# A change to a kernel

A Trainium2 kernel in raw Bass. Each change is traced through the code before it is run; then its result is given, and at the end why.

## The inputs

From the reference program:

~~~python
D_MODEL = 1024
BATCH = 1
SEQ = 256
DEPTH = 2
N_MIXERS = 2
N_A = (DEPTH + 1) // 2
N_B = DEPTH // 2
LRU_WIDTH = D_MODEL
N_LRU_BLOCKS = 4
LRU_BLOCK = LRU_WIDTH // N_LRU_BLOCKS
CONV_WIDTH = 4
LRU_C = 8.0
A_MIN = 0.9
A_MAX = 0.999
HEAD_DIM = 64
N_HEADS = D_MODEL // HEAD_DIM
Q_BLOCK = 128
D_FF = int(math.ceil(8 * D_MODEL / 3 / 256)) * 256
RMS_EPS = 1e-6
DEPTH_2 = 1
MOBA_HEADS = 8
MOBA_HEAD_DIM = 64
MOBA_BLOCK = 256
MOBA_TOPK = 3
MOBA_Q_CHUNK = 64
DIFF_HEADS = 4
DIFF_HEAD_DIM = 64
ATTN_Q_BLOCK = 128
ROPE_THETA = 10000.0
N_GROUPS = 4
EXPERTS_PER_GROUP = 8
N_EXPERTS = N_GROUPS * EXPERTS_PER_GROUP
EXPERT_TOPK = 2
D_EXPERT = 512
NORM_EPS = 1e-6
NEG_INF = -1e30
MOBA_WIDTH = MOBA_HEADS * MOBA_HEAD_DIM
DIFF_QK_WIDTH = DIFF_HEADS * 2 * DIFF_HEAD_DIM
DIFF_V_WIDTH = DIFF_HEADS * 2 * DIFF_HEAD_DIM
_SEGMENTS = (MOBA_WIDTH, MOBA_WIDTH, MOBA_WIDTH, DIFF_QK_WIDTH, DIFF_QK_WIDTH, DIFF_V_WIDTH, D_MODEL, D_MODEL)
IN_WIDTH = sum(_SEGMENTS)
def setup_inputs(seed=0):
    out = dict(first_inputs(seed))
    for name, value in second_inputs(seed + 1).items():
        if name != "x":
            out[name + "_2"] = value
    return out
def setup_inputs(seed=0):
    import zlib
    import numpy as np
    out = dict(_drawn_inputs(seed))
    spreads = {}
    factors = {'lru_gate_b': 8.0,
     'b_ada_2': 3.224,
     'norm1_g_2': 8.0,
     'lambda_q1_2': 8.0,
     'lambda_k1_2': 8.0,
     'lambda_k2_2': 8.0,
     'diff_subln_g_2': 8.0,
     'norm2_g_2': 5.242,
     'b_group_2': 7.684,
     'b_expert_2': 8.0,
     'final_g_2': 2.949}
    for name, (base, spread) in spreads.items():
        noise = np.random.default_rng([zlib.crc32(name.encode()), seed]).standard_normal(out[name].shape)
        drawn = base * np.exp(spread * noise) if base else spread * noise
        out[name] = jnp.asarray(drawn.astype(out[name].dtype))
    for name, factor in factors.items():
        out[name] = (out[name] * factor).astype(out[name].dtype)
    return out
~~~

## The kernel

This version passes the check below. Parts that the changes do not touch are left out, as marked.

~~~python
from contextlib import ExitStack
import numpy as np
import concourse.bass as bass
from concourse import mybir
F32 = mybir.dt.float32
F32R = mybir.dt.float32r
BF16 = mybir.dt.bfloat16
I32 = mybir.dt.int32
ALU = mybir.AluOpType
ACT = mybir.ActivationFunctionType
AX_X = mybir.AxisListType.X
P = 128
SEQ = 256
D = 1024
KC = D // P
TC = SEQ // P
# ... lines 17 to 20 left out
HD = 64
N_EXP, N_GRP, GRP = 32, 4, 8
D_EXP = 512
EC = D_EXP // P
SLOTS = 2 * SEQ
SC = SLOTS // P
WIN = 64
SLOT_PAD = SLOTS + WIN
EPS = 1e-6
SCALE = HD ** -0.5
NEG = -1e30
LAM_INIT = 0.2
HALF = KC // 2
C_ID, C_AFTER, C_BEFORE, C_ONES, C_ROT, C_STICK, C_NEG = 0, 128, 256, 384, 512, 640, 1024
# ... lines 35 to 40 stand in the diff
         + ["q0", "q1", "k0", "k1", "v0", "v1", "wo0", "wo1"] + [f"ffn1_{i}" for i in range(FFN_STEPS)]
         + ["qm", "km", "vm", "qd", "kd", "vd", "gm0", "gm1", "gd0", "gd1", "pm", "pd", "out0", "out1"])
RING = [n for n in UNITS if not n.startswith("ffn")]
PLACES = 3
UNIT = 4096
FFN_UNIT = 6144
MATRIX = 4096
# ... lines 48 to 50 left out
EXP_LN_TABLE = 6
# ... lines 52 to 63 left out
             "gm0": "gm1", "gm1": "gm3", "gd0": "gd1", "gd1": "gd3", "pm": "ym3", "pd": "yd3"}
def summed_by(name):
    return SUMMED.index(name) + 1
# ... lines 67 to 73 stand in the diff
        def sem(name):
            return ctx.enter_context(nc.semaphore(name))
        with nc.sbuf_tensor("parts", [P, 3 * MATRIX], F32R) as parts:
            pass
# ... lines 78 to 80 left out
        xT = sb("xT", [P, KC, SEQ])
        with nc.sbuf_tensor("big_parts", [P, 2048 + 9728], F32R) as big_parts:
            pass
        with nc.sbuf_tensor("big_half", [P, 2 * (2048 + 9728)], BF16) as big_half:
            pass
# ... lines 86 to 97 stand in the diff
        before = cst[:, C_BEFORE:C_BEFORE + P]
        ones = cst[:, C_ONES:C_ONES + P]
        rot = cst[:, C_ROT:C_ROT + P]
        not_before = cst[:, C_STICK:C_STICK + P]
        minus_ones = cst[:, C_STICK + P:C_STICK + 2 * P]
        negm = cst[:, C_NEG:C_NEG + 384]
        iota8 = cst[:, C_IOTA:C_IOTA + GRP]
        row_no = cst[:, C_ROW:C_ROW + 1]
        def flat(lo, n):
            return big[:, lo:lo + n]
        def fm(lo, k=KC):
            return flat(lo, k * SEQ).rearrange("p (k t) -> p k t", k=k)
        hT = fm(0)
        WORK = 2048
# ... lines 112 to 134 left out
        TMP = WORK + 8192
        rope = flat(TMP, 512)
        rope_t = flat(TMP + 512, 512)
        rope_u = flat(TMP + 1024, 512)
        ada_place = [wbuf[:, at:at + UNIT].rearrange("p (j f) -> p j f", j=ADA_GROUP) for at in (2 * MATRIX, 3 * MATRIX + FFN_UNIT)]
        c_row = wbuf[:, 6 * MATRIX - D:6 * MATRIX]
# ... lines 141 to 147 stand in the diff
        spread = flat(10752, 1024).rearrange("p (j t) -> p j t", j=2)
        slot_bc, weight_bc = flat(9728, 512), flat(10240, 512)
        diag_g = flat(10752, KC * P).rearrange("p (k j) -> p k j", k=KC)
        xw = [flat(2048 + i * KC * WIN, KC * WIN).rearrange("p (k s) -> p k s", k=KC) for i in range(EXPERT_SLOTS)]
        xw_more = flat(3584, KC * WIN).rearrange("p (k s) -> p k s", k=KC)
        silE, hidE = flat(4096, 256), flat(4352, 256)
        hidT = flat(4608, 2 * P).rearrange("p (j s) -> p j s", j=2)
        yE = [flat(512 * q, 512) for q in range(2)]
        comb = [flat(1024 + 256 * q, SEQ) for q in range(2)]
# ... lines 157 to 163 stand in the diff
        a_loaded = [sem(f"a_loaded{i}") for i in range(3)]
        fi_loaded = [sem(f"fi_loaded{i}") for i in range(2)]
        fo_loaded = [sem(f"fo_loaded{i}") for i in range(2)]
        unit_summed = sem("unit_summed")
        ada_loaded = [sem(f"ada_loaded{i}") for i in range(2)]
        ada_used = sem("ada_used")
        gates_in = sem("gates_in")
        const_in, cols_in, x_in, rope_in, route_in = (sem(n) for n in ("const_in", "cols_in", "x_in", "rope_in", "route_in"))
        slotno_in = sem("slotno_in")
        lam_in = sem("lam_in")
        tile_done = sem("tile_done")
        evac = [sem(f"evac{b}") for b in range(4)]
        ones_ready, c_in, silu_c = sem("ones_ready"), sem("c_in"), sem("silu_c")
        x_ready = sem("x_ready")
        sq_done, sum_done, ms_done, root_done = (sem(n) for n in ("sq_done", "sum_done", "ms_done", "root_done"))
        h_part, h_ready = sem("h_part"), sem("h_ready")
        dve_ch, act_ch = sem("dve_ch"), sem("act_ch")
        sp8_ready = sem("sp8_ready")
        conv_done, tanh_done, tanh_kept, mult_done, gelu_done, y_done = (
            sem(n) for n in ("conv_done", "tanh_done", "tanh_kept", "mult_done", "gelu_done", "y_done"))
        ffn_g, ffn_gu, ffn_silu, ffn_hid, ffn_hid_hi, ffn_hid_lo = (
            sem(n) for n in ("ffn_g", "ffn_gu", "ffn_silu", "ffn_hid", "ffn_hid_hi", "ffn_hid_lo"))
        fh_hi, fh_lo, fg_hi, fg_lo, fu_hi, fu_lo, fd_hi, fd_lo = (
            sem(n) for n in ("fh_hi", "fh_lo", "fg_hi", "fg_lo", "fu_hi", "fu_lo", "fd_hi", "fd_lo"))
        mask_ready_half = sem("mask_ready_half")
        z_done, soft_done, sp_done, suf_done, w_done, o_done, o_evac = (
            sem(n) for n in ("z_done", "soft_done", "sp_done", "suf_done", "w_done", "o_done", "o_evac"))
        mod_ready = sem("mod_ready")
        roped = sem("roped")
        s_done, s_max, p_exp, p_norm, t_done, pt_evac, av_done, av_evac = (
            sem(n) for n in ("s_done", "s_max", "p_exp", "p_norm", "t_done", "pt_evac", "av_done", "av_evac"))
# ... lines 195 to 200 stand in the diff
            sem(n) for n in ("htok_pe", "htok_ev", "pick_ready", "spread_ready", "gather_pe", "gather_ev", "spread_pe", "spread_ev"))
        info_ready = sem("info_ready")
        gu_loaded = [sem(f"gu_loaded{i}") for i in range(EXPERT_SLOTS)]
        d_loaded = [sem(f"d_loaded{i}") for i in range(EXPERT_SLOTS)]
        def steps(name):
            return [sem(f"{name}_first"), sem(f"{name}_more")]
# ... lines 207 to 213 stand in the diff
        def unit_view(name):
            at = RING.index(name) % PLACES * UNIT
            v = ring_a[:, at:at + UNIT]
# ... lines 217 to 278 left out
        def window(start, w):
            at = nc.s_assert_within(start + w * WIN, 0, SLOTS, skip_runtime_bounds_check_because="w * WIN is less than the expert's slots, which end by SLOTS, or w is 0")
# ... lines 281 to 293 left out
        def _(sp):
            sp.dma_start(xT[:], a["x"].rearrange("p (k t) -> p k t", k=KC)).then_inc(x_in, 16)
            def load_unit(name):
# ... lines 297 to 300 left out
                dst = unit_view(name)
# ... lines 302 to 370 left out
            sp.wait_ge(stored, 16 * TC)
        @block.gpsimd
        def _(pool):
            wait_used(pool, f"ffn0_{FFN_STEPS - 1}")
            pool.dma_start(c_row, a["c_2"].to_broadcast([P, D])).then_inc(c_in, 16)
            for u in range(ADA_UNITS):
# ... lines 377 to 386 stand in the diff
                start = start_of(pool, e)
                n_more, before_more = more_windows(pool, e)
                with pool.If(n_more > 0), pool.Fori(0, n_more) as w:
                    nc.gpsimd.tensor_copy(xw_more, xs[:, :, window(start, w + 1)]).then_inc(xw_ready[1], 1)
                    pool.wait_ge(more_done, before_more + w + 1)
                pool.wait_ge(gu_done[0], e + 1)
                nc.gpsimd.tensor_copy(xw[s], xs[:, :, window(start, 0)]).then_inc(xw_ready[0], 1)
# ... lines 394 to 398 left out
            pool.wait_ge(spread_ev, 2)
            for k in range(KC):
                ins = nc.gpsimd.tensor_scalar(diag_g[:, k], ident, col(R_FIN + k, 1), None, ALU.mult)
            ins.then_inc(diag_ready, 1)
        @block.scalar
        def _(act):
            n_chain = [0]
            def link(ins):
                n_chain[0] += 1
                ins.then_inc(act_ch, 1)
                act.wait_ge(act_ch, n_chain[0])
            def norm_square(n):
                for b in range(4):
                    if n:
                        act.wait_ge(x_ready, 4 * (n - 1) + b + 1)
                    elif b == 0:
                        act.wait_ge(x_in, 16)
                    nc.scalar.activation((hT if n else square_0)[:, 2 * b:2 * b + 2], xT[:, 2 * b:2 * b + 2], ACT.Square).then_inc(sq_done, 1)
            def norm_root(n):
                act.wait_ge(ms_done, n + 1)
                nc.scalar.activation(rstd[:], rstd[:], ACT.Sqrt).then_inc(root_done, 1)
            def norm_shift(n, shift):
                for k in range(KC):
                    act.wait_ge(h_part, KC * (n - 3) + k + 1)
                    nc.scalar.activation(hT[:, k], hT[:, k], ACT.Identity, bias=ada[:, shift + k:shift + k + 1]).then_inc(h_ready, 1)
# ... lines 424 to 453 left out
            for n in range(4):
                for g in range(2):
                    name = f"gate{n}_{g}"
                    wait_tile(act, name)
                    for d in range(2):
                        m = 2 * n + d
                        dst = (rg, ib)[g][:, m]
# ... lines 461 to 467 left out
                hf = n // 2
# ... lines 469 to 560 left out
            act.wait_ge(mod_ready, 4)
            nc.scalar.activation(small[:, 300:302], small[:, 298:300], ACT.Exp).then_inc(mod_ready, 1)
            def expo(s):
# ... lines 564 to 566 left out
                nc.scalar.activation(p[:, 128:384], p[:, 128:384], ACT.Exp, bias=small[:, m + 1:m + 2],
                                     accum_out=small[:, t + 1:t + 2]).then_inc(p_exp, 1)
            def pt_copy(u):
# ... lines 570 to 572 left out
                nc.scalar.activation(ptb[u % 2], ps[:, 6, 0:384], ACT.Copy).then_inc(pt_evac, 1)
            def av_copy(u):
                act.wait_ge(av_done, u + 1)
                dst = qm[:, u // 2] if u < 8 else qd[:, u - 8]
                nc.scalar.activation(dst, ps[:, 7, 0:256], ACT.Copy).then_inc(av_evac, 1)
            def gate(name, dst):
                wait_tile(act, name)
                nc.scalar.activation(dst, bank(name), ACT.Sigmoid).then_inc(evac_sem(name), 1)
# ... lines 581 to 592 left out
                if u >= 8 or u % 2 == 1:
                    av_copy(u)
            act.wait_ge(av_evac, 8)
# ... lines 596 to 604 stand in the diff
                                           bias=small[:, 96 + c:97 + c], accum_out=small[:, 110 + c:111 + c])
# ... lines 606 to 621 stand in the diff
                nc.scalar.activation(silE, ps[:, 0, 0:256], ACT.Silu).then_inc(silu_done[q], 1)
                act.wait_ge(down_done[q], count + 1)
                nc.scalar.activation(yE[q], ps[:, 2, :], ACT.Copy).then_inc(y_ev[q], 1)
            nc.scalar.activation(small[:, 388:389], ones[:, 0:1], ACT.Silu)
            nc.scalar.nop().then_inc(y_ev[0], 1)
# ... lines 627 to 637 left out
            for c in range(TC):
                act.wait_ge(fin_pe, 2 * c + 1)
                nc.scalar.activation(otok[:, c, 0:512], ps[:, 2 * c, :], ACT.Identity, scale=small[:, 392 + c:393 + c]).then_inc(fin_ev[c], 1)
        @block.vector
        def _(dve):
            n_chain = [0]
            def link(ins):
                n_chain[0] += 1
                ins.then_inc(dve_ch, 1)
                dve.wait_ge(dve_ch, n_chain[0])
            def norm_scale(n, gains, done=h_part, after=lambda k: None):
                dst = xT if done is x_ready else hT
                dve.wait_ge(sum_done, n + 1)
                nc.vector.tensor_scalar(rstd[:], ps[:, SUM_BANK[n], 0:SEQ], 1.0 / D, EPS, ALU.mult, ALU.add).then_inc(ms_done, 1)
                dve.wait_ge(root_done, n + 1)
                link(nc.vector.reciprocal(rstd[:], rstd[:]))
                for k in range(KC):
                    ins = nc.vector.scalar_tensor_tensor(out=dst[:, k], in0=xT[:, k], scalar=gains(k), in1=rstd[:], op0=ALU.mult, op1=ALU.mult)
                    if done is not x_ready or k % 2 == 1:
                        ins.then_inc(done, 1)
                    after(k)
# ... lines 659 to 680 left out
            def subtract(lo, whole, hi, hi_sem, count, done):
# ... lines 682 to 793 left out
            def ada_product(u, j):
                w, at = ada_place[u % 2][:, j], ADA_GROUP * u + j
# ... lines 796 to 899 left out
            link(nc.vector.tensor_scalar(flat(0, 1024), ps[:, 4:6, :].rearrange("p b n -> p (b n)"), 1.0 / P, EPS, ALU.mult, ALU.add))
            nc.vector.nop().then_inc(oms_done, 1)
            dve.wait_ge(oroot_done, 1)
            link(nc.vector.reciprocal(flat(0, 1024), flat(0, 1024)))
# ... lines 904 to 914 stand in the diff
                wait_evac(dve, f"ym{i}")
                g2 = gd[:, 2 * i:2 * i + 2]
                nc.vector.tensor_tensor(g2, bank(f"yd{i}").rearrange("p (k t) -> p k t", k=2), g2, ALU.mult).then_inc(evac_sem(f"yd{i}"), 1)
                wait_evac(dve, f"yd{i}")
                nc.vector.tensor_tensor(gm[:, 2 * i:2 * i + 2], gm[:, 2 * i:2 * i + 2], g2, ALU.add).then_inc(merged_ready, 1)
            def gated_residual(at, bank0):
                for k in range(KC):
                    ins = nc.vector.scalar_tensor_tensor(out=xT[:, k], in0=ps[:, bank0 + k // 2, (k % 2) * 256:(k % 2 + 1) * 256],
                                                         scalar=ada[:, at + k:at + k + 1], in1=xT[:, k], op0=ALU.mult, op1=ALU.add)
                    if k % 2 == 1:
# ... lines 925 to 995 stand in the diff
            link(V.tensor_tensor_scan(sm(128, 32), cst[:, C_ONES:C_ONES + 32], sm(96, 32), 0.0, ALU.mult, ALU.add))
            link(V.tensor_tensor(sm(128, 32), sm(128, 32), sm(96, 32), ALU.subtract))
# ... lines 998 to 1014 stand in the diff
                dve.wait_ge(silu_done[q], count + 1)
                V.tensor_tensor(hidE, silE, ps[:, 0, 256:512], ALU.mult).then_inc(hid_done[q], 1)
# ... lines 1017 to 1021 left out
                ins.then_inc(comb_ready[q], 1)
                dve.wait_ge(comb_ready[q], 2 * count + (1 if q else 2))
                V.tensor_tensor(comb[q], comb[q], comb_t[q], ALU.add).then_inc(comb_ready[q], 1)
# ... lines 1025 to 1033 left out
            V.tensor_scalar(small[:, 390:392], ps[:, 0, 0:TC], 1.0 / D, EPS, ALU.mult, ALU.add).then_inc(fin_ms, 1)
# ... lines 1035 to 1041 left out
        def _(pe):
            mm = nc.tensor.matmul
            def norm_sums(n):
                for k in range(KC):
                    if k % 2 == 0:
                        pe.wait_ge(sq_done, 4 * n + k // 2 + 1)
                    ins = mm(ps[:, SUM_BANK[n], 0:SEQ], ones, (hT if n else square_0)[:, k], start=(k == 0), stop=(k == KC - 1))
                ins.then_inc(sum_done, 1)
# ... lines 1050 to 1054 left out
            def wait_rows(i, k):
                pe.wait_ge(h_ready, KC * i + k + 1)
# ... lines 1057 to 1157 left out
            def scores(c):
# ... lines 1159 to 1164 left out
                for lo, hi, ks, q0 in ((0, 256, 0, 0), (256, 384, P, P)):
                    for h in range(2):
                        rows = slice(h * HD, (h + 1) * HD)
# ... lines 1168 to 1219 left out
            def softmax_scores(s):
                q, k = (qm, km) if s < 8 else (qd, kd)
                c, lo = (s % 8) // 2, (s % 2) * HD
# ... lines 1223 to 1246 left out
            for u in range(12):
# ... lines 1248 to 1273 left out
                mm(b[:, 128:256], v1, pt[:, 256:384], start=False, stop=True, skip_group_check=True).then_inc(av_done, 1)
            pe.wait_ge(osq_done, 1)
            for i in range(4):
                ins = mm(ps[:, 4 + i // 2, (i % 2) * 256:(i % 2 + 1) * 256], ones, fm(0, 4)[:, i], start=True, stop=True)
            ins.then_inc(osum_done, 1)
# ... lines 1279 to 1284 stand in the diff
                product_pair(f"yd{i}", unit_view("pd"), 2 * i, 4, qd)
            for u in range(2):
                wait_unit(pe, f"out{u}")
# ... lines 1288 to 1323 stand in the diff
            def combine(q, start=False, stop=False):
                for j in range(HALF):
                    for h in range(2):
                        at = HALF * h + j
                        ins = mm(ps[:, 4 + at // 2, (at % 2) * SEQ:(at % 2 + 1) * SEQ], yE[q][h * WIN:(h + 1) * WIN, j * P:(j + 1) * P], comb[q][h * WIN:(h + 1) * WIN, :],
                                 start=(start and at % 2 == 0), stop=stop, skip_group_check=True)
                return ins
            def pe_window(q, count, s, loads, between):
# ... lines 1332 to 1334 left out
                for k in range(KC):
                    for h in range(2):
                        at = ps[h * WIN:(h + 1) * WIN, 0, :].rearrange("p (m f) -> p m f", m=2)
# ... lines 1338 to 1351 left out
            def expert(e, s, loads):
                def combine_previous():
                    pe.wait_ge(y_ev[0], e + 1)
                    pe.wait_ge(comb_ready[0], 2 * e + 1)
                    combine(0)
                n_more, before_more = more_windows(pe, e)
                with pe.If(n_more > 0), pe.Fori(0, n_more) as w:
                    pe.wait_ge(y_ev[0], e + 1)
                    pe_window(1, before_more + w, s, loads, lambda: None)
                    pe.wait_ge(y_ev[1], before_more + w + 1)
                    pe.wait_ge(comb_ready[1], 2 * (before_more + w) + 2)
# ... lines 1363 to 1370 stand in the diff
            for e in range(N_EXP - N_EXP % EXPERT_SLOTS, N_EXP):
                expert(e, e % EXPERT_SLOTS, e // EXPERT_SLOTS + 1)
            pe.wait_ge(y_ev[0], N_EXP + 1)
            pe.wait_ge(comb_ready[0], 2 * N_EXP + 1)
# ... lines 1375 to 1381 stand in the diff
            pe.wait_ge(diag_ready, 1)
            pe.wait_ge(fin_ms, 1)
            for c in range(TC):
# ... lines 1385 to 1413 left out
_INS = ["x", "mix_norm", "ffn_norm", "final_norm", "lru_w_in", "lru_b_in", "lru_conv_w", "lru_conv_b", "lru_gate_w", "lru_gate_b",
# ... lines 1415 to 1418 left out
_ROWS_A = ["mix_norm", "ffn_norm", "lru_b_in", "lru_conv_w", "lru_conv_b", "lru_gate_b", "lru_lambda", "lru_b_out", "final_norm"]
_ROWS_B = ["norm1_g_2", "norm2_g_2", "final_g_2", "b_ada_2", "diff_subln_g_2"]
_ROUTE = ["w_group_2", "w_expert_2"]
_ROW_VALUES = ["b_group_2", "b_expert_2", "lambda_q1_2", "lambda_k1_2", "lambda_q2_2", "lambda_k2_2"]
def kernel(**inputs):
# ... lines 1424 to 1426 left out
    arrays, aps = {}, {}
    given = {name: np.ascontiguousarray(inputs[name]) for name in _INS if name not in _ROWS_A + _ROWS_B + _ROUTE + _ROW_VALUES}
    given["columns"] = np.ascontiguousarray(np.concatenate([np.asarray(inputs[name]).reshape(-1, P) for name in _ROWS_A + _ROWS_B]).T)
    given["x"] = np.ascontiguousarray(np.asarray(inputs["x"])[0].T.reshape(KC, P, SEQ).transpose(1, 0, 2).reshape(P, KC * SEQ))
# ... lines 1431 to 1443 stand in the diff
~~~

## The check

Each version is built for the chip and then run in the instruction-level simulator with its race detector on. The run must end, and the outputs must be finite and agree with the reference within bounds. A version can fail by a data race, a semaphore race, a deadlock, NaN or inf, wrong values, a read of memory that it has not written, or a refusal by the build. The simulator fills memory that was never written with NaN and refuses most reads of bytes that still belong to an earlier tile.

## Change 1, to the kernel above

~~~diff
--- before.py
+++ after.py
@@ -35,6 +35,7 @@
 C_IOTA = 1408
 C_ROW = C_IOTA + GRP
 N_CONST = C_ROW + 1
+N_ROUTE = N_GRP + N_EXP
 R_MIX, R_FFN, R_BIN, R_CW, R_CB, R_GB, R_LAM, R_BOUT, R_FIN1, N_ROWS_A = 0, 16, 32, 48, 80, 88, 104, 112, 120, 128
 R_N1, R_N2, R_FIN, R_ADA, R_SUB, N_ROWS_B = 0, 8, 16, 24, 72, 73
 UNITS = (["rec0", "rec1", "gates", "gb0", "gb1", "lo0", "lo1"] + [f"ffn0_{i}" for i in range(FFN_STEPS)]
@@ -67,7 +68,7 @@
 ADA_UNITS = 12
 ADA_GROUP = 4
 ADA_EARLY = 10
-def program(nc, a, out):
+def program(nc, a, mod_dram, out):
     with ExitStack() as ctx:
         def sb(name, shape, dt=F32):
             return ctx.enter_context(nc.sbuf_tensor(name, shape, dt))
@@ -86,12 +87,17 @@
         big = sb("big", [P, 2048 + 9728])
         cst = sb("cst", [P, N_CONST])
         cols = sb("cols", [P, N_ROWS_A + N_ROWS_B])
+        with nc.sbuf_tensor("rstd_half", [P, 2 * SEQ], BF16) as count_half:
+            pass
         rstd = sb("rstd", [P, SEQ])
         ada = sb("ada", [P, 48])
         gain = sb("gain", [P, 2, KC])
         small = sb("small", [P, 400])
         bias36 = sb("bias36", [P, N_GRP + N_EXP])
         info = sb("info", [1, 3 * N_EXP], I32)
+        turned_mod = small[:, 256:272]
+        both_parts = small[:, 324:324 + N_ROUTE]
+        before_half, ones_half, mask_half = count_half[:, 0:P], count_half[:, P:2 * P], count_half[:, 2 * P:2 * P + 2 * N_EXP]
         ps = ctx.enter_context(nc.psum_tensor("ps", [P, 8, 512], F32))
         ident = cst[:, C_ID:C_ID + P]
         after = cst[:, C_AFTER:C_AFTER + P]
@@ -141,7 +147,10 @@
         pbuf = [flat(TMP + 384 * i, 384) for i in range(2)]
         ptb = [flat(TMP + 768 + 384 * i, 384) for i in range(2)]
         h2tok = flat(2048, 2048).rearrange("p (c f) -> p c f", c=TC)
-        pick = flat(4096, 1024).rearrange("p (c s) -> p c s", c=TC)
+        h2_part = [big_parts[:, lo:lo + 2048].rearrange("p (c f) -> p c f", c=TC) for lo in (0, 2048)]
+        pick = big_parts[:, 4096:5120].rearrange("p (c s) -> p c s", c=TC)
+        part_logits = flat(9728, SEQ)
+        zero_half = big_half[:, 2 * 10752:2 * 10752 + 512]
         slot_no = flat(5120, SLOTS)
         pick_t = flat(5632, SLOTS)
         xs = flat(5120, KC * SLOT_PAD).rearrange("p (k s) -> p k s", k=KC)
@@ -157,7 +166,7 @@
         comb_t = [flat(1536 + 256 * q, SEQ) for q in range(2)]
         row_slot, row_slot_t = flat(4864, SEQ // WIN * N_EXP), flat(1536, SEQ // WIN * N_EXP)
         otok = flat(2048, 2048).rearrange("p (c f) -> p c f", c=TC)
-        w_route = flat(WORK + 9728 - KC * 36, KC * 36).rearrange("p (k n) -> p k n", k=KC)
+        w_route, route_t = (flat(TMP + 512 * i, KC * WIN).rearrange("p (k n) -> p k n", k=KC) for i in range(2))
         def col(row, table=0):
             i = row + (N_ROWS_A if table else 0)
             return cols[:, i:i + 1]
@@ -195,6 +204,9 @@
         osq_done, osum_done, oms_done, oroot_done, on_ready = (
             sem(n) for n in ("osq_done", "osum_done", "oms_done", "oroot_done", "on_ready"))
         merged_ready = sem("merged_ready")
+        mod_stored, mod_turned, route_sum, route_shift = (sem(n) for n in ("mod_stored", "mod_turned", "route_sum", "route_shift"))
+        part_done, part_ev, row_sq, half_ms, row_rstd, logit_read, zero_ready, h2_hi, h2_lo = (
+            sem(n) for n in ("part_done", "part_ev", "row_sq", "half_ms", "row_rstd", "logit_read", "zero_ready", "h2_hi", "h2_lo"))
         logit_done, gexp_done, gmax_done, e2_done, m2_ready, mask_ready, pos_done = (
             sem(n) for n in ("logit_done", "gexp_done", "gmax_done", "e2_done", "m2_ready", "mask_ready", "pos_done"))
         htok_pe, htok_ev, pick_ready, spread_ready, gather_pe, gather_ev, spread_pe, spread_ev = (
@@ -207,7 +219,7 @@
         xw_ready, gu_done, silu_done, hid_done, hidT_pe, hidT_ev, down_done, y_ev, comb_ready = (
             steps(n) for n in ("xw_ready", "gu_done", "silu_done", "hid_done", "hidT_pe", "hidT_ev", "down_done", "y_ev", "comb_ready"))
         more_done = sem("more_done")
-        first_zero, diag_ready = sem("first_zero"), sem("diag_ready")
+        diag_ready = sem("diag_ready")
         y2_done, fin_sum, fin_ms, fin_root, fin_rstd, fin_pe, stored = (
             sem(n) for n in ("y2_done", "fin_sum", "fin_ms", "fin_root", "fin_rstd", "fin_pe", "stored"))
         fin_ev = [sem(f"fin_ev{c}") for c in range(TC)]
@@ -377,10 +389,19 @@
                 if u >= 2:
                     pool.wait_ge(ada_used, u - 1)
                 pool.dma_start(ada_place[u % 2], a["w_ada_2"][:, ADA_GROUP * u:ADA_GROUP * (u + 1), :]).then_inc(ada_loaded[u % 2], 16)
+            pool.wait_ge(mod_ready, 2)
+            for v, at in enumerate((gain[:, 1], ada[:, 24:32])):
+                pool.dma_start(mod_dram[v].rearrange("(k p) -> p k", p=P), at, allow_slow_non_contiguous=True).then_inc(mod_stored, 16)
+            pool.wait_ge(mod_stored, 32)
+            pool.dma_start(turned_mod.rearrange("p (v k) -> p v k", v=2), mod_dram.rearrange("v (p k) -> p v k", k=KC)).then_inc(mod_turned, 16)
             pool.wait_ge(av_done, 12)
             pool.dma_start(w_route, a["w_route"].rearrange("p (k n) -> p k n", k=KC)).then_inc(route_in, 16)
             pool.wait_ge(x_ready, 4 * 6)
             pool.dma_start(slot_no, a["slot_numbers"]).then_inc(slotno_in, 16)
+            for i, q in enumerate((0, 2, 1, 3)):
+                at = (slice(None), q // 2, slice((q % 2) * 512, (q % 2 + 1) * 512))
+                pool.wait_ge(h2_hi, i + 1)
+                nc.gpsimd.tensor_tensor(h2_part[1][at], h2tok[at], h2_part[0][at].bitcast(F32), ALU.subtract).then_inc(h2_lo, 1)
             pool.wait_ge(gather_ev, KC + 1)
             pool.wait_ge(info_ready, 1)
             def expert(e, s):
@@ -596,9 +617,25 @@
             nc.scalar.activation(fm(0, 4), qd, ACT.Square).then_inc(osq_done, 1)
             act.wait_ge(oms_done, 1)
             nc.scalar.activation(fm(0, 4), fm(0, 4), ACT.Sqrt).then_inc(oroot_done, 1)
-            norm_square(6)
-            norm_root(6)
-            norm_shift(6, 24)
+            act.add_instruction(mybir.InstLoadActFuncSet(name=nc.get_next_instruction_name(), act_func_set_id=EXP_LN_TABLE, ins=[], outs=[]))
+            order = (0, 2, 1, 3)
+            for i, q in enumerate(order):
+                act.wait_ge(htok_pe, i + 1)
+                c, hf = q // 2, q % 2
+                nc.scalar.activation(h2tok[:, c, hf * 512:(hf + 1) * 512], ps[:, q, :], ACT.Square,
+                                     accum_out=small[:, 288 + q:289 + q]).then_inc(row_sq, 1)
+            act.wait_ge(half_ms, 1)
+            act.wait_ge(row_sq, 4)
+            for c in range(TC):
+                ins = nc.scalar.activation(small[:, 294 + c:295 + c], small[:, 289 + 2 * c:290 + 2 * c], ACT.Ln, scale=1.0 / D, bias=small[:, 292 + c:293 + c])
+            link(ins)
+            nc.scalar.activation(small[:, 294:296], small[:, 294:296], ACT.Exp, scale=-0.5).then_inc(row_rstd, 1)
+            act.wait_ge(row_rstd, 1)
+            for i, q in enumerate(order):
+                c, hf = q // 2, q % 2
+                at = (slice(None), c, slice(hf * 512, (hf + 1) * 512))
+                nc.scalar.activation(h2tok[at], ps[:, q, :], ACT.Identity, scale=small[:, 294 + c:295 + c])
+                nc.scalar.activation(h2_part[0][at], ps[:, q, :], ACT.Identity, scale=small[:, 294 + c:295 + c]).then_inc(h2_hi, 1)
             for c in range(TC):
                 act.wait_ge(gmax_done, 1)
                 ins = nc.scalar.activation(small[:, 100 + 4 * c:104 + 4 * c], small[:, 36 * c:36 * c + 4], ACT.Exp,
@@ -606,16 +643,15 @@
             ins.then_inc(gexp_done, 1)
             act.wait_ge(m2_ready, 1)
             nc.scalar.activation(small[:, 114:116], small[:, 112:114], ACT.Exp).then_inc(e2_done, 1)
-            for q in range(4):
-                act.wait_ge(htok_pe, q + 1)
-                nc.scalar.activation(h2tok[:, q // 2, (q % 2) * 512:(q % 2 + 1) * 512], ps[:, q, :], ACT.Copy).then_inc(htok_ev, 1)
+            act.wait_ge(mod_turned, 16)
             for k in range(KC):
                 act.wait_ge(gather_pe, k + 1)
-                nc.scalar.activation(xs[:, k, 0:SLOTS], ps[:, k % 4, :], ACT.Copy).then_inc(gather_ev, 1)
+                nc.scalar.activation(xs[:, k, 0:SLOTS], ps[:, k % 4, :], ACT.Identity, scale=turned_mod[:, k:k + 1],
+                                     bias=turned_mod[:, KC + k:KC + k + 1]).then_inc(gather_ev, 1)
             act.wait_ge(spread_pe, 1)
-            nc.scalar.activation(slot_bc, ps[:, 4, :], ACT.Identity, bias=1.0).then_inc(spread_ev, 1)
+            nc.scalar.activation(slot_bc, ps[:, 0, :], ACT.Identity, bias=1.0).then_inc(spread_ev, 1)
             act.wait_ge(spread_pe, 2)
-            nc.scalar.activation(weight_bc, ps[:, 5, :], ACT.Copy).then_inc(spread_ev, 1)
+            nc.scalar.activation(weight_bc, ps[:, 1, :], ACT.Copy).then_inc(spread_ev, 1)
             act.wait_ge(info_ready, 1)
             def act_window(q, count):
                 act.wait_ge(gu_done[q], count + (1 if q else 1 + EXPERT_SLOTS))
@@ -904,11 +940,18 @@
             link(nc.vector.tensor_scalar(small[:, 303:304], col(R_SUB, 1), 1.0 - LAM_INIT, None, ALU.mult))
             nc.vector.scalar_tensor_tensor(out=flat(WORK + 3072, 1024), in0=flat(WORK + 3072, 1024), scalar=small[:, 303:304], in1=flat(0, 1024),
                                            op0=ALU.mult, op1=ALU.mult).then_inc(on_ready, 1)
+            dve.wait_ge(route_in, 16)
+            shift_w = small[:, 160:160 + WIN]
+            link(nc.vector.tensor_tensor(route_t, w_route, ada[:, 24:32].unsqueeze(2).to_broadcast([P, KC, WIN]), ALU.mult))
+            nc.vector.reduce_sum(shift_w, route_t.rearrange("p k n -> p n k"), AX_X)
+            nc.vector.tensor_tensor(w_route, w_route, gain[:, 1].unsqueeze(2).to_broadcast([P, KC, WIN]), ALU.mult).then_inc(route_sum, 1)
             for i in range(4):
                 wait_tile(dve, f"ym{i}")
                 wait_evac(dve, f"gm{i}")
                 g2 = gm[:, 2 * i:2 * i + 2]
                 nc.vector.tensor_tensor(g2, bank(f"ym{i}").rearrange("p (k t) -> p k t", k=2), g2, ALU.mult).then_inc(evac_sem(f"ym{i}"), 1)
+            dve.wait_ge(route_shift, 1)
+            nc.vector.tensor_tensor(bias36[:], bias36[:], ps[:, 7, 0:N_ROUTE], ALU.add)
             for i in range(4):
                 wait_tile(dve, f"yd{i}")
                 wait_evac(dve, f"gd{i}")
@@ -925,71 +968,83 @@
                         ins.then_inc(x_ready, 1)
             wait_used(dve, "out1")
             gated_residual(16, 4)
-            norm_scale(6, lambda k: gain[:, 1, k:k + 1])
-            dve.wait_ge(logit_done, 1)
             def sm(lo, n=1):
                 return small[:, lo:lo + n]
-            def both(f):
-                for c in range(TC):
-                    ins = f(c)
-                link(ins)
+            def by_chunk(lo, n):
+                return sm(lo, TC * n).rearrange("p (c n) -> p c n", c=TC)
+            def over(lo, n):
+                return sm(lo, TC).unsqueeze(2).to_broadcast([P, TC, n])
             V = nc.vector
-            LG, OHG, EM, O1, O2 = 0, 80, 120, 160, 224
-            both(lambda c: V.tensor_tensor(sm(LG + 36 * c, 36), ps[:, 4, 36 * c:36 * c + 36], bias36[:], ALU.add))
-            both(lambda c: V.reduce_max(sm(94 + c), sm(LG + 36 * c, 4), AX_X))
+            LG, GMAX, OHG, EM, T1, T2, O1, O2 = 0, 94, 80, 120, 136, 152, 160, 224
+            for h in range(2):
+                rows = slice(h * WIN, (h + 1) * WIN)
+                V.tensor_copy(both_parts[rows], ident[rows, h * WIN:h * WIN + N_ROUTE])
+            V.tensor_copy(before_half, before)
+            V.tensor_copy(ones_half, ones)
+            V.memset(zero_half, 0.0).then_inc(zero_ready, 1)
+            dve.wait_ge(row_sq, 2)
+            V.tensor_scalar(sm(292, 2), sm(288, 4).rearrange("p (c h) -> p h c", c=TC)[:, 0], 1.0 / D, EPS, ALU.mult, ALU.add).then_inc(half_ms, 1)
+            dve.wait_ge(part_done, 1)
+            V.tensor_copy(part_logits, ps[:, 4, 0:SEQ]).then_inc(part_ev, 1)
+            dve.wait_ge(logit_done, 1)
+            dve.wait_ge(row_rstd, 1)
             for c in range(TC):
-                ins = V.tensor_scalar(sm(96 + c), sm(94 + c), -1.0, None, ALU.mult)
-            ins.then_inc(gmax_done, 1)
+                ins = V.scalar_tensor_tensor(out=sm(LG + N_ROUTE * c, N_ROUTE), in0=ps[:, 5, N_ROUTE * c:N_ROUTE * (c + 1)], scalar=sm(294 + c), in1=bias36[:],
+                                             op0=ALU.mult, op1=ALU.add)
+            ins.then_inc(logit_read, 1)
+            dve.wait_ge(logit_read, 1)
+            logits = by_chunk(LG, N_ROUTE)
+            link(V.reduce_max(sm(GMAX, 2), logits[:, :, 0:N_GRP], AX_X))
+            V.tensor_scalar(sm(96, 2), sm(GMAX, 2), -1.0, None, ALU.mult).then_inc(gmax_done, 1)
             def first_max(src, n, top, dst, tmp):
-                both(lambda c: V.tensor_scalar(sm(dst(c), n), sm(src(c), n), sm(top(c)), -64.0, ALU.is_equal, ALU.mult))
-                both(lambda c: V.tensor_tensor(sm(dst(c), n), sm(dst(c), n), iota8[:, 0:n], ALU.add))
-                both(lambda c: V.tensor_reduce(sm(tmp + c), sm(dst(c), n), AX_X, ALU.min))
-                both(lambda c: V.tensor_scalar(sm(dst(c), n), sm(dst(c), n), sm(tmp + c), None, ALU.is_equal))
-            first_max(lambda c: LG + 36 * c, 4, lambda c: 94 + c, lambda c: OHG + 4 * c, 116)
-            both(lambda c: V.tensor_scalar(sm(EM + 8 * c, 8), sm(LG + 36 * c + 4, 8), sm(OHG + 4 * c), None, ALU.mult))
-            for g in range(1, N_GRP):
-                both(lambda c: V.scalar_tensor_tensor(out=sm(EM + 8 * c, 8), in0=sm(LG + 36 * c + 4 + 8 * g, 8), scalar=sm(OHG + 4 * c + g),
-                                                      in1=sm(EM + 8 * c, 8), op0=ALU.mult, op1=ALU.add))
-            both(lambda c: V.reduce_max(sm(118 + c), sm(EM + 8 * c, 8), AX_X))
-            first_max(lambda c: EM + 8 * c, 8, lambda c: 118 + c, lambda c: 136 + 8 * c, 116)
-            both(lambda c: V.scalar_tensor_tensor(out=sm(EM + 8 * c, 8), in0=sm(136 + 8 * c, 8), scalar=-3e38, in1=sm(EM + 8 * c, 8),
-                                                  op0=ALU.mult, op1=ALU.add))
-            both(lambda c: V.reduce_max(sm(152 + c), sm(EM + 8 * c, 8), AX_X))
+                link(V.tensor_tensor(dst, src, over(top, n), ALU.is_equal))
+                link(V.scalar_tensor_tensor(out=dst, in0=dst, scalar=-64.0, in1=iota8[:, 0:n].unsqueeze(1).to_broadcast([P, TC, n]), op0=ALU.mult, op1=ALU.add))
+                link(V.tensor_reduce(sm(tmp, 2), dst, AX_X, ALU.min))
+                link(V.tensor_tensor(dst, dst, over(tmp, n), ALU.is_equal))
+            group = by_chunk(OHG, N_GRP)
+            first_max(logits[:, :, 0:N_GRP], N_GRP, GMAX, group, 116)
+            group_of = group.unsqueeze(3).to_broadcast([P, TC, N_GRP, GRP])
+            def spread_out(lo):
+                return sm(lo, TC * N_EXP).rearrange("p (c g e) -> p c g e", c=TC, g=N_GRP)
+            link(V.tensor_tensor(spread_out(O1), logits[:, :, N_GRP:].rearrange("p c (g e) -> p c g e", g=N_GRP), group_of, ALU.mult))
+            own = by_chunk(EM, GRP)
+            link(V.reduce_sum(own, spread_out(O1).rearrange("p c g e -> p c e g"), AX_X))
+            link(V.reduce_max(sm(118, 2), own, AX_X))
+            first = by_chunk(T1, GRP)
+            first_max(own, GRP, 118, first, 116)
+            link(V.scalar_tensor_tensor(out=own, in0=first, scalar=-3e38, in1=own, op0=ALU.mult, op1=ALU.add))
+            link(V.reduce_max(sm(T2, 2), own, AX_X))
+            V.tensor_tensor(sm(112, 2), sm(T2, 2), sm(118, 2), ALU.subtract).then_inc(m2_ready, 1)
+            first_max(own, GRP, T2, own, 116)
+            for lo, chosen in ((O1, first), (O2, own)):
+                ins = V.tensor_tensor(spread_out(lo), chosen.unsqueeze(2).to_broadcast([P, TC, N_GRP, GRP]), group_of, ALU.mult)
+            link(ins)
+            V.tensor_tensor(mask_half, sm(O1, 64), sm(O2, 64), ALU.add).then_inc(mask_ready, 1)
+            dve.wait_ge(gexp_done, 1)
+            dve.wait_ge(pos_done, 1)
+            START = 0
+            link(V.tensor_tensor_scan(sm(32, 32), cst[:, C_ONES:C_ONES + 32], ps[:, 0, 64:96], 0.0, ALU.mult, ALU.add))
+            link(V.tensor_tensor(sm(START, 32), sm(32, 32), ps[:, 0, 64:96], ALU.subtract))
+            places = by_chunk(320, N_EXP)
+            link(V.tensor_tensor(places, ps[:, 0, 0:64].rearrange("p (c n) -> p c n", c=TC), sm(START, 32).unsqueeze(1).to_broadcast([P, TC, N_EXP]), ALU.add))
+            chosen = sm(O1, 128).rearrange("p (o n) -> p o n", o=2)
+            link(V.tensor_tensor(chosen, chosen, sm(320, 64).unsqueeze(1).to_broadcast([P, 2, 64]), ALU.mult))
+            link(V.reduce_sum(sm(384, 4), sm(O1, 128).rearrange("p (o n) -> p o n", o=4), AX_X))
+            dve.wait_ge(slotno_in, 16)
             for c in range(TC):
-                ins = V.tensor_tensor(sm(112 + c), sm(152 + c), sm(118 + c), ALU.subtract)
-            ins.then_inc(m2_ready, 1)
-            first_max(lambda c: EM + 8 * c, 8, lambda c: 152 + c, lambda c: EM + 8 * c, 116)
+                link(V.tensor_scalar(pick_t, slot_no, sm(384 + c), None, ALU.is_equal))
+                V.scalar_tensor_tensor(out=pick[:, c], in0=slot_no, scalar=sm(386 + c), in1=pick_t, op0=ALU.is_equal, op1=ALU.add).then_inc(pick_ready, 1)
+                dve.wait_ge(pick_ready, c + 1)
             dve.wait_ge(e2_done, 1)
-            dve.wait_ge(gexp_done, 1)
             link(V.tensor_scalar(sm(154, 2), sm(114, 2), 1.0, None, ALU.add))
             link(V.tensor_tensor(sm(154, 2), sm(154, 2), sm(110, 2), ALU.mult))
             link(V.reciprocal(sm(154, 2), sm(154, 2)))
             link(V.tensor_tensor(sm(156, 2), sm(154, 2), sm(114, 2), ALU.mult))
-            for g in range(N_GRP):
-                for c in range(TC):
-                    V.tensor_scalar(sm(O1 + 32 * c + 8 * g, 8), sm(136 + 8 * c, 8), sm(OHG + 4 * c + g), None, ALU.mult)
-                    ins = V.tensor_scalar(sm(O2 + 32 * c + 8 * g, 8), sm(EM + 8 * c, 8), sm(OHG + 4 * c + g), None, ALU.mult)
-            link(ins)
-            V.tensor_tensor(sm(320, 64), sm(O1, 64), sm(O2, 64), ALU.add).then_inc(mask_ready, 1)
-            dve.wait_ge(pos_done, 1)
-            START = 0
-            link(V.tensor_copy(sm(32, 32), ps[:, 5, 64:96]))
-            link(V.tensor_tensor_scan(sm(START, 32), cst[:, C_ONES:C_ONES + 32], sm(32, 32), 0.0, ALU.mult, ALU.add))
-            link(V.tensor_tensor(sm(START, 32), sm(START, 32), sm(32, 32), ALU.subtract))
-            both(lambda c: V.tensor_tensor(sm(320 + 32 * c, 32), ps[:, 5, 32 * c:32 * c + 32], sm(START, 32), ALU.add))
-            link(V.tensor_tensor(sm(O1, 64), sm(O1, 64), sm(320, 64), ALU.mult))
-            link(V.tensor_tensor(sm(O2, 64), sm(O2, 64), sm(320, 64), ALU.mult))
-            both(lambda c: V.reduce_sum(sm(384 + c), sm(O1 + 32 * c, 32), AX_X))
-            both(lambda c: V.reduce_sum(sm(386 + c), sm(O2 + 32 * c, 32), AX_X))
-            dve.wait_ge(slotno_in, 16)
-            for c in range(TC):
-                link(V.tensor_scalar(pick_t, slot_no, sm(384 + c), None, ALU.is_equal))
-                link(V.scalar_tensor_tensor(out=pick[:, c], in0=slot_no, scalar=sm(386 + c), in1=pick_t, op0=ALU.is_equal, op1=ALU.add))
-            V.nop().then_inc(pick_ready, 1)
             for i, lo in enumerate((384, 386, 154, 156)):
                 for c in range(TC):
                     ins = V.tensor_scalar(spread[:, i // 2, (i % 2) * SEQ + c * P:(i % 2) * SEQ + (c + 1) * P], ident, sm(lo + c), None, ALU.mult)
             ins.then_inc(spread_ready, 1)
+            link(V.tensor_tensor(sm(32, 32), sm(32, 32), sm(START, 32), ALU.subtract))
             link(V.tensor_scalar(sm(96, 32), sm(32, 32), float(WIN), None, ALU.is_gt))
             for w in range(2, SEQ // WIN):
                 link(V.scalar_tensor_tensor(out=sm(96, 32), in0=sm(32, 32), scalar=float(w * WIN), in1=sm(96, 32), op0=ALU.is_gt, op1=ALU.add))
@@ -998,17 +1053,15 @@
             V.tensor_copy(info[:, 0:32], small[0:1, 0:32])
             V.tensor_copy(info[:, 32:64], small[0:1, 96:128])
             V.tensor_copy(info[:, 64:96], small[0:1, 128:160]).then_inc(info_ready, 1)
+            dve.wait_ge(gather_pe, KC)
+            V.memset(xs[:, :, SLOTS:], 0.0).then_inc(gather_ev, 1)
             for w in range(SEQ // WIN):
                 V.tensor_scalar(row_slot_t[:, w * N_EXP:(w + 1) * N_EXP], sm(START, 32), row_no, float(w * WIN + 1), ALU.add, ALU.add)
                 ins = V.tensor_scalar(sm(160 + w * N_EXP, 32), sm(32, 32), float(-w * WIN), row_no, ALU.add, ALU.is_gt)
             link(ins)
+            link(V.tensor_tensor(row_slot, row_slot_t, sm(160, 128), ALU.mult))
             V.memset(yE[0], 0.0)
-            V.memset(comb[0], 0.0).then_inc(first_zero, 1)
-            V.nop().then_inc(comb_ready[0], 1)
-            dve.wait_ge(gather_pe, KC)
-            V.tensor_tensor(row_slot, row_slot_t, sm(160, 128), ALU.mult)
-            link(V.memset(xs[:, :, SLOTS:], 0.0))
-            V.nop().then_inc(gather_ev, 1)
+            V.memset(comb[0], 0.0).then_inc(comb_ready[0], 1)
             dve.wait_ge(info_ready, 1)
             dve.wait_ge(spread_ev, 2)
             def dve_window(q, count, at):
@@ -1279,6 +1332,8 @@
             wait_unit(pe, "pm")
             for i in range(4):
                 product_pair(f"ym{i}", unit_view("pm"), 2 * i, 4, qm)
+            pe.wait_ge(route_sum, 1)
+            mm(ps[:, 7, 0:N_ROUTE], ones, small[:, 160:160 + N_ROUTE], start=True, stop=True).then_inc(route_shift, 1)
             pe.wait_ge(on_ready, 1)
             wait_unit(pe, "pd")
             for i in range(4):
@@ -1288,36 +1343,52 @@
                 pe.wait_ge(merged_ready, 2 * u + 2)
                 ins = accumulate(unit_view(f"out{u}"), 4, 4 * u, lambda k: gm[:, k], u == 0, u == 1)
                 ins.then_inc(unit_summed, 1)
-            norm_sums(6)
-            pe.wait_ge(route_in, 16)
+            for b in range(4):
+                pe.wait_ge(x_ready, 4 * 5 + b + 1)
+                for h in range(2):
+                    ins = mm(ps[h * WIN:(h + 1) * WIN, 4, 0:SEQ], w_route[:, 2 * b + h], xT[:, 2 * b + h], start=(b == 0), stop=(b == 3))
+                if b == 3:
+                    ins.then_inc(part_done, 1)
+                for c in range(TC):
+                    for k in range(2 * b, 2 * b + 2):
+                        ins = nc.tensor.transpose(ps[:, 2 * c + k // 4, (k % 4) * P:(k % 4 + 1) * P], xT[:, k, c * P:(c + 1) * P], ident)
+                    if b % 2 == 1:
+                        ins.then_inc(htok_pe, 1)
+            pe.wait_ge(part_ev, 1)
             for c in range(TC):
-                for k in range(KC):
-                    wait_rows(5, k)
-                    ins = mm(ps[:, 4, 36 * c:36 * c + 36], hT[:, k, c * P:(c + 1) * P], w_route[:, k], start=(k == 0), stop=(k == KC - 1))
+                ins = mm(ps[:, 5, N_ROUTE * c:N_ROUTE * (c + 1)], part_logits[:, c * P:(c + 1) * P], both_parts, start=True, stop=True)
             ins.then_inc(logit_done, 1)
-            for q in range(4):
-                for j in range(4):
-                    ins = nc.tensor.transpose(ps[:, q, j * P:(j + 1) * P], hT[:, 4 * (q % 2) + j, (q // 2) * P:(q // 2 + 1) * P], ident)
-                ins.then_inc(htok_pe, 1)
+            pe.wait_ge(logit_read, 1)
+            pe.wait_ge(zero_ready, 1)
+            for b in range(4, 8):
+                mm(ps[:, b, :], zero_half[:, 0:P], zero_half, start=True, stop=False, skip_group_check=True)
+            pe.wait_ge(h2_hi, 4)
             pe.wait_ge(mask_ready, 1)
-            m0, m1 = small[:, 320:352], small[:, 352:384]
-            mm(ps[:, 5, 0:32], before, m0, start=True, stop=True)
-            mm(ps[:, 5, 32:64], ones, m0, start=True, stop=False)
-            mm(ps[:, 5, 32:64], before, m1, start=False, stop=True)
-            mm(ps[:, 5, 64:96], ones, m0, start=True, stop=False)
-            mm(ps[:, 5, 64:96], ones, m1, start=False, stop=True).then_inc(pos_done, 1)
-            pe.wait_ge(htok_ev, 4)
+            at, m0, m1 = ps[:, 0, :], mask_half[:, 0:N_EXP], mask_half[:, N_EXP:]
+            mm(at[:, 0:64], before_half, mask_half, start=True, stop=False, skip_group_check=True)
+            mm(at[:, 32:64], ones_half, m0, start=False, stop=True, skip_group_check=True)
+            mm(at[:, 64:96], ones_half, m0, start=False, stop=False, skip_group_check=True)
+            mm(at[:, 64:96], ones_half, m1, start=False, stop=True, skip_group_check=True).then_inc(pos_done, 1)
+            def gather(k, c):
+                for i, part in enumerate(h2_part):
+                    turned = part[:, c].rearrange("t (p k) -> t k p", k=KC)[:, k]
+                    ins = mm(ps[:, k % 4, :], turned, pick[:, c], start=(c == 0 and i == 0), stop=(c == TC - 1 and i == 1))
+                return ins
+            pe.wait_ge(h2_lo, 4)
             pe.wait_ge(pick_ready, 1)
-            for k in range(KC):
-                if k >= 4:
-                    pe.wait_ge(gather_ev, k - 3)
-                for c in range(TC):
-                    turned = h2tok[:, c].rearrange("t (p k) -> t k p", k=KC)[:, k]
-                    ins = mm(ps[:, k % 4, :], turned, pick[:, c], start=(c == 0), stop=(c == TC - 1))
-                ins.then_inc(gather_pe, 1)
+            for k in range(4):
+                gather(k, 0)
+            pe.wait_ge(pick_ready, 2)
+            for k in range(4):
+                gather(k, 1).then_inc(gather_pe, 1)
+            for k in range(4, KC):
+                pe.wait_ge(gather_ev, k - 3)
+                gather(k, 0)
+                gather(k, 1).then_inc(gather_pe, 1)
             pe.wait_ge(spread_ready, 1)
             for q in range(2):
-                mm(ps[:, 4 + q, :], ones, spread[:, q], start=True, stop=True).then_inc(spread_pe, 1)
+                pe.wait_ge(gather_ev, 5 + q)
+                mm(ps[:, q, :], ones, spread[:, q], start=True, stop=True).then_inc(spread_pe, 1)
             pe.wait_ge(gather_ev, KC + 1)
             pe.wait_ge(spread_ev, 2)
             pe.wait_ge(info_ready, 1)
@@ -1363,8 +1434,6 @@
                     combine(1).then_inc(more_done, 1)
                 pe_window(0, e, s, loads, combine_previous)
             nc.tensor.nop().then_inc(gu_done[0], EXPERT_SLOTS)
-            pe.wait_ge(first_zero, 1)
-            combine(0, start=True)
             with pe.Fori(0, N_EXP // EXPERT_SLOTS) as j:
                 for s in range(EXPERT_SLOTS):
                     expert(EXPERT_SLOTS * j + s, s, j + 1)
@@ -1375,7 +1444,7 @@
             combine(0, stop=True).then_inc(y2_done, 1)
             for k in range(KC):
                 if k % 2 == 0:
-                    pe.wait_ge(sq_done, 4 * 7 + k // 2 + 1)
+                    pe.wait_ge(sq_done, 4 * 6 + k // 2 + 1)
                 for c in range(TC):
                     ins = mm(ps[:, 0, c:c + 1], hT[:, k, c * P:(c + 1) * P], ones[:, 0:1], start=(k == 0 and c == 0), stop=(k == KC - 1), skip_group_check=True)
             ins.then_inc(fin_sum, 1)
@@ -1431,13 +1500,15 @@
     given["w_down_2"] = np.ascontiguousarray(np.asarray(inputs["w_down_2"]).reshape(1, N_EXP, EC, P, D).transpose(0, 1, 3, 2, 4))
     given["rows"] = np.ascontiguousarray(np.concatenate([np.asarray(inputs[name]).reshape(1, -1) for name in _ROW_VALUES], axis=1))
     given["w_route"] = np.ascontiguousarray(np.concatenate([np.asarray(inputs[name])[0] for name in _ROUTE], axis=1)
-                                            .reshape(KC, P, -1).transpose(1, 0, 2).reshape(P, -1))
+                                            .reshape(KC, P, N_ROUTE).transpose(1, 0, 2))
+    given["w_route"] = np.pad(given["w_route"], ((0, 0), (0, 0), (0, WIN - N_ROUTE))).reshape(P, KC * WIN)
     given["w_ada_2"] = np.ascontiguousarray(np.asarray(inputs["w_ada_2"])[0].T.reshape(6 * KC, P, D).transpose(1, 0, 2))
     given["c_2"] = np.ascontiguousarray(np.asarray(inputs["c_2"]).reshape(1, D))
     for name, array in {**given, **constant_arrays()}.items():
         arrays[f"in_{name}"] = array
         aps[name] = nc.dram_tensor(f"in_{name}", array.shape, mybir.dt.from_np(array.dtype), kind="ExternalInput").ap()
     out = nc.dram_tensor("out", (1, SEQ, D), F32, kind="ExternalOutput").ap()
-    program(nc, aps, out)
+    mod_dram = nc.dram_tensor("mod_dram", (2, D), F32).ap()
+    program(nc, aps, mod_dram, out)
     result = _run(nc, [arrays], core_ids=[0])
     return result.results[0]["out"]
~~~

### Trace

**Step 1. The diff, hunk by hunk.**
- Constants: `N_ROUTE` = 36. `program` gains `mod_dram`.
- Buffers: `count_half` is a BF16 view declared just before `rstd`. `turned_mod` is `small` 256..271, and `both_parts` is `small` 324..359.
- Views: `h2_part` is `big_parts` 0..2047 and 2048..4095. `pick` moves to `big_parts`. `part_logits` is 9728..9983, and `zero_half` covers words 10752..11007.
- `w_route` and `route_t` are 512 words each, at TMP = 10240 and 10752.
- Semaphores: thirteen added, `first_zero` removed.
- Pool: stores gain and shift to DRAM, loads them back turned, and subtracts for `h2_lo`.
- ACT: norm 6 is replaced by row squares, Ln/Exp and two scaled copies. The gather evacuation now uses `turned_mod` as scale and bias. The spreads move from banks 4, 5 to banks 0, 1.
- DVE: the routing weights are scaled, and the top-2 code is batched over both chunks.
- PE: transposes come before the norm, partial logits use bank 4, logits use bank 5, zeroing covers banks 4..7, counts use bank 0, and gather runs over two parts.
- Host: `w_route` is padded to 64 columns, and `mod_dram` is created.

**Step 2. Do the aliases in `big` and `rstd` hold?**
`count_half` uses 128 + 128 + 64 = 320 of 512 halves, inside the 1024 bytes of `rstd`. DVE read `rstd` for norm 5 before `V.tensor_copy(before_half, before)`, and the norm 6 calls on `rstd` are gone. `zero_half` takes words 10752..11007, over `route_t`. The `reduce_sum` that reads `route_t` is followed by `dve.wait_ge(route_shift, 1)`, which PE signals behind `route_sum`, and by the residual. `spread` later overwrites `zero_half`, but DVE has passed `dve.wait_ge(pos_done, 1)` by then, and the PE zeroing matmuls precede the one that increments `pos_done`. TensorE matmuls complete in program order according to the Trainium skill's TensorE page, so these aliases hold.

**Step 3. Transposes and row statistics.**
For b = 0 and 1, PE fills banks 0 and 2. At b = 1 it increments `htok_pe` for c = 0, then c = 1, so counts 1 and 2 mean banks 0 and 2. At b = 3, counts 3 and 4 mean banks 1 and 3. ACT uses `order = (0, 2, 1, 3)`, which agrees. While ACT reads bank 0, PE writes banks 2, 1, 3 and 4.

`half_ms` reads columns 288 and 290 (q = 0, 2) after `row_sq` ≥ 2. Ln reads 289 and 291 with bias 292 and 293, so the root covers both halves. ACT then writes `h2tok` and `h2_part[0]`, and Pool subtracts in the same order `(0, 2, 1, 3)` behind `h2_hi`. The second part lies on the `h2tok` bytes and is written in place, element for element. That agrees.

**Step 4. Logits.**
The two row halves of bank 4 hold partial sums over even and odd k. `both_parts` is an identity on each half, so the second matmul adds them. `part_ev` guards `part_logits`. The write of `both_parts` precedes `part_ev` on DVE, with further DVE instructions between. `places` (320..383) later overwrites `both_parts`, after `logit_done`. No fault here.

**Step 5. Who else writes `small` 256..271?**
`turned_mod = small[:, 256:272]` is filled by the Pool DMA with `.then_inc(mod_turned, 16)`. DVE has `O1, O2 = 160, 224`, and `spread_out(lo)` is `sm(lo, TC * N_EXP)`, 64 columns. For O2 that is 224..287, which contains 256..271 entirely.

The loop `for lo, chosen in ((O1, first), (O2, own))` writes all of it. Then `V.tensor_tensor(chosen, chosen, ...)` over `sm(O1, 128)` writes 160..287 again.

Is that DVE write ordered against the DMA? The only printed wait on `mod_turned` is `act.wait_ge(mod_turned, 16)`. ACT reaches it after the Exp that increments `e2_done`. DVE writes O2 after `m2_ready`, and between that and the O2 write it takes no wait on any ACT increment that follows `mod_turned`. DVE earlier waited on `route_in`, a later DMA from Pool. The DMA page says a later DMA's completion does not establish that an earlier one has landed. So the DMA write and the DVE write of 256..271 have no order.

**Step 6. What does the reader of `turned_mod` see?**
ACT evacuates `xs` with `scale=turned_mod[:, k:k + 1]` and `bias=turned_mod[:, KC + k:...]` after `gather_pe` ≥ k + 1. `gather_pe` follows `pick_ready`, which follows both O2 writes. If the DMA landed early, as its place before the softmax suggests, columns 256..271 now hold chunk 1's second-choice mask times slot positions instead of gain and shift. The expert inputs would be wrong.

**Step 7. A further access to the same columns.**
DVE waits `gather_pe` ≥ KC = 8, memsets the `xs` tail, and runs `sm(160 + w * N_EXP, 32)` for w = 0..3. At w = 3 this writes 256..287. ACT's k = 7 evacuation also starts from `gather_pe` ≥ 8 and reads columns 263 and 271, and k = 4..6 may still be pending. DVE waits on `gather_pe`, not on ACT's `gather_ev`, so this read and write are unordered too. This pair does not depend on the DMA order.

**Step 8. Spread banks and `gather_ev`.**
PE waits `gather_ev` ≥ 5 before writing bank 0, meaning ACT's k = 4. The memset also increments: `V.memset(xs[:, :, SLOTS:], 0.0).then_inc(gather_ev, 1)` after `gather_pe` ≥ 8. PE reaches `gather_pe` 8 once ACT has counted 4. The value 5 can therefore come from ACT's k = 4 or from DVE's memset. That is an ambiguous wait, and bank 0 could be overwritten while ACT still reads it. It arises later than step 5.

**Step 9. Remaining places.**
The zeroing matmuls replace the first `combine(0, start=True)`. They set every column of banks 4..7, and later combines accumulate. `comb_ready[0]` still gets its single initial increment, and `first_zero` has no printed waiter left. The reuse of bank 7 for `route_shift` depends on earlier uses of that bank, some of whose lines are left out. The gather's F32R parts and `pick` share one dtype.

**Step 10. Weighing.**
The overlap of `turned_mod` with O2 is fixed by literal column numbers. The first meeting is the DVE write of O2 against the unordered DMA write, followed by the w = 3 write against ACT's read. The ambiguous `gather_ev` wait comes after the O2 write, and the wrong values would show only at the comparison. With the race detector on, the forecast is a data race in `small`, with a semaphore race and wrong values as the next likely reports.

Verdict before the run: it fails with a data race (chance of passing: 4 in 100).

### Result

The version failed with a semaphore race.

~~~text
SemaphoreRace: DVE (I-2451) increments semaphore 206:gather_ev from 7 to 8 and is not ordered after PE (I-5611)'s wait for it >= 5, which can be met by Activation (I-1370) (incremented it to 5) and also by this update: on hardware the wait may pass after either.
~~~

## Trying a fix

Step 8 names it: DVE I-2451, the memset's `gather_ev` increment, is unordered against PE I-5611's wait for 5, besides Activation I-1370. It must follow Activation's eight counts. Steps 5 and 7's overwritten `turned_mod` needs columns likely dead after attention, `ada` 0..15, loaded behind `av_done`.

~~~diff
--- before.py
+++ after.py
@@ -96,5 +96,5 @@
         bias36 = sb("bias36", [P, N_GRP + N_EXP])
         info = sb("info", [1, 3 * N_EXP], I32)
-        turned_mod = small[:, 256:272]
+        turned_mod = ada[:, 0:16]
         both_parts = small[:, 324:324 + N_ROUTE]
         before_half, ones_half, mask_half = count_half[:, 0:P], count_half[:, P:2 * P], count_half[:, 2 * P:2 * P + 2 * N_EXP]
@@ -394,6 +394,6 @@
                 pool.dma_start(mod_dram[v].rearrange("(k p) -> p k", p=P), at, allow_slow_non_contiguous=True).then_inc(mod_stored, 16)
             pool.wait_ge(mod_stored, 32)
+            pool.wait_ge(av_done, 12)
             pool.dma_start(turned_mod.rearrange("p (v k) -> p v k", v=2), mod_dram.rearrange("v (p k) -> p v k", k=KC)).then_inc(mod_turned, 16)
-            pool.wait_ge(av_done, 12)
             pool.dma_start(w_route, a["w_route"].rearrange("p (k n) -> p k n", k=KC)).then_inc(route_in, 16)
             pool.wait_ge(x_ready, 4 * 6)
@@ -1054,5 +1054,5 @@
             V.tensor_copy(info[:, 32:64], small[0:1, 96:128])
             V.tensor_copy(info[:, 64:96], small[0:1, 128:160]).then_inc(info_ready, 1)
-            dve.wait_ge(gather_pe, KC)
+            dve.wait_ge(gather_ev, KC)
             V.memset(xs[:, :, SLOTS:], 0.0).then_inc(gather_ev, 1)
             for w in range(SEQ // WIN):
~~~

Activation alone can bring `gather_ev` to 8, so the memset's ninth increment follows the counts that PE's waits for 5 and 6 need. Totals stay the same, and no wait forms a cycle. `turned_mod` no longer meets O2 or the row masks. The risk is a left-out late use of `ada` columns 0..15; the printed uses start at 16, and attention's end should leave the first shift and scale unused. Another hidden fault is possible. Chance of passing: 77 in 100.

The patched version passed the check.

The run confirms that the patched version passes; it was not run on a chip. The patch cures the ambiguous count. The try's "must follow Activation's eight counts" is stricter than needed: for the count it is enough that the memset's increment is ordered after PE's wait for 6, or after Activation's sixth count. It gives up the overlap of the memset, and of the DVE work behind it, with ACT's last `xs` evacuations, and the load of `turned_mod` during attention. That `ada` 0..15 is dead after attention was a guess at left-out lines. No run tested the move of `turned_mod` alone. Its need rests on the printed code: DVE writes all of `small` 224..287 before `pick_ready`, and ACT reads `turned_mod` only after that, so the same columns cannot hold both.

## Why change 1 failed

The rule comes from the message: an increment that a wait did not count is safe when it is ordered after that wait or after the increments that the wait counted. The wait for 6 has the same weakness as the wait for 5.

Before the change, PE's intermediate waits were for 1 to 4, all passed before `gather_pe` 8, and KC + 1 = 9 needs every increment.

On a chip (not run) the early order would let PE write bank 0 or 1 while ACT still reads it, which the Trainium skill's PSUM page gives as a collision with wrong data.

The trace in hindsight. Step 8 had the reported fault, missing only that q = 1 waits for 6 in the same way. Step 10 went wrong: it put "the DVE write of O2 against the unordered DMA write" first. It assumed that the checker would report that pair, which step 5 had found. The checker did not, and why is not shown. Step 5's "have no order" is itself unsupported: the sentence of the DMA page that it leans on is about HWDGE queues, while both loads are issued from Pool. There, by the same page, all 16 engines post an increment, each after that engine's earlier writes, so the full `route_in` count speaks for the earlier load as well. That order does not make the overlap harmless.

The other race, step 7's w = 3 write of `small` 256..287, stands after the memset on DVE's own queue. The printed order of those lines puts the memset's `gather_ev` increment first, so step 10 also ranked that pair too early.

The overlap itself is real: O2 is 224..287 and `turned_mod` was 256..271, so the gain and shift would be overwritten if the DMA landed first. Wrong values would show only at the final comparison, which the failing run did not reach. The patched version lacks this overlap, since `turned_mod = ada[:, 0:16]` leaves `small`.

To carry over. When a change adds a wait for an intermediate count on a semaphore that two engines increment, check whether the other engine's increment can supply that count. When ranking faults, compare their places on the same queue.
